# A change to a kernel

A Trainium2 kernel in raw Bass. Each change is traced through the code before it is run; then its result is given, and at the end why.

## The inputs

From the reference program:

~~~python
D_MODEL = 1024
BATCH = 1
SEQ = 512
DEPTH = 2
DEC_BATCH = 8
DEC_SEQ = 4
PAST_LEN = 2048
PAGE_SIZE = 128
HEAD_DIM = 64
N_Q_HEADS = 12
N_KV_HEADS = 4
GQA_GROUP = N_Q_HEADS // N_KV_HEADS
WINDOW = 128
Q_BLOCK = WINDOW
ROPE_THETA = 10000.0
CONV_CH = N_Q_HEADS * HEAD_DIM
CONV_W = 3
N_MEM = 256
N_X_HEADS = 4
X_DIM = N_X_HEADS * HEAD_DIM
D_FF = 4 * D_MODEL
N_MIXERS = 2
N_ATT_LAYERS = (DEPTH + 1) // 2
N_CONV_LAYERS = DEPTH // 2
ATT_IN = N_Q_HEADS * HEAD_DIM + 2 * N_KV_HEADS * HEAD_DIM + X_DIM
CONV_IN = 3 * CONV_CH + X_DIM
MIX_OUT = CONV_CH + X_DIM
EPS = 1e-6
NEG = -1e30
kernel_name = "hybrid_swa_sink_shortconv_memxattn_step"
_drawn_inputs = setup_inputs
def setup_inputs(seed: int = 0) -> dict:
    key = jax.random.key(seed)
    ks = jax.random.split(key, 24)
    f32 = jnp.float32
    def nrm(k, shape, scale=1.0):
        return jax.random.normal(k, shape, f32) * scale
    def gain(k, shape):
        return 1.0 + 0.05 * jax.random.normal(k, shape, f32)
    return {
        "x_prompt": nrm(ks[0], (BATCH, SEQ, D_MODEL)),
        "x_sample": nrm(ks[1], (DEC_BATCH, DEC_SEQ, D_MODEL)),
        "mem_prompt": nrm(ks[2], (BATCH, N_MEM, D_MODEL)),
        "cache_swa_k": nrm(ks[3], (N_ATT_LAYERS, DEC_BATCH, WINDOW, N_KV_HEADS, HEAD_DIM)),
        "cache_swa_v": nrm(ks[4], (N_ATT_LAYERS, DEC_BATCH, WINDOW, N_KV_HEADS, HEAD_DIM)),
        "state_conv": nrm(ks[5], (N_CONV_LAYERS, DEC_BATCH, CONV_W - 1, CONV_CH)),
        "cache_mem_k": nrm(ks[6], (DEPTH, DEC_BATCH, N_MEM, N_X_HEADS, HEAD_DIM)),
        "cache_mem_v": nrm(ks[7], (DEPTH, DEC_BATCH, N_MEM, N_X_HEADS, HEAD_DIM)),
        "norm_mix": gain(ks[8], (DEPTH, D_MODEL)),
        "w_in_att": nrm(ks[9], (N_ATT_LAYERS, D_MODEL, ATT_IN), D_MODEL ** -0.5),
        "q_norm_att": gain(ks[10], (N_ATT_LAYERS, HEAD_DIM)),
        "k_norm_att": gain(ks[11], (N_ATT_LAYERS, HEAD_DIM)),
        "sinks": nrm(ks[12], (N_ATT_LAYERS, N_Q_HEADS), 0.5),
        "w_in_conv": nrm(ks[13], (N_CONV_LAYERS, D_MODEL, CONV_IN), D_MODEL ** -0.5),
        "conv_w": nrm(ks[14], (N_CONV_LAYERS, CONV_W, CONV_CH), CONV_W ** -0.5),
        "norm_mem": gain(ks[15], (DEPTH, D_MODEL)),
        "w_mem_kv": nrm(ks[16], (DEPTH, D_MODEL, 2 * X_DIM), D_MODEL ** -0.5),
        "q_norm_x": gain(ks[17], (DEPTH, HEAD_DIM)),
        "k_norm_x": gain(ks[18], (DEPTH, HEAD_DIM)),
        "w_out": nrm(ks[19], (DEPTH, MIX_OUT, D_MODEL), MIX_OUT ** -0.5),
        "norm_mlp": gain(ks[20], (DEPTH, D_MODEL)),
        "w_up": nrm(ks[21], (DEPTH, D_MODEL, D_FF), D_MODEL ** -0.5),
        "w_down": nrm(ks[22], (DEPTH, D_FF, D_MODEL), D_FF ** -0.5),
    }
def setup_inputs(seed=0):
    import zlib
    import numpy as np
    out = dict(_drawn_inputs(seed))
    spreads = {}
    factors = {'q_norm_att': 5.609, 'sinks': 8.0, 'q_norm_x': 8.0}
    for name, (base, spread) in spreads.items():
        noise = np.random.default_rng([zlib.crc32(name.encode()), seed]).standard_normal(out[name].shape)
        drawn = base * np.exp(spread * noise) if base else spread * noise
        out[name] = __import__('jax').numpy.asarray(drawn.astype(out[name].dtype))
    for name, factor in factors.items():
        out[name] = (out[name] * factor).astype(out[name].dtype)
    return out
~~~

## The kernel

This version passes the check below. Parts that the changes do not touch are left out, as marked.

~~~python
from contextlib import ExitStack
import numpy as np
import concourse.bass as bass
from concourse import mybir
D = 1024
SEQ = 512
SB, ST = 8, 4
NS = SB * ST
NT = SEQ + NS
HALF = NT // 2
KC = D // 128
NMEM = 256
# ... lines 13 to 19 left out
QROW = 32
# ... lines 21 to 24 left out
DUO = 256
Q_MEM, Q_ATT, Q_OUT0 = 0, 2, 5
# ... lines 27 to 32 left out
C_HG = C_G + 48
# ... lines 34 to 36 left out
C_IDENT = C_SROW + 4
C_ONES = C_IDENT + 128
C_HEAD = C_ONES + 128
C_MASKP = C_HEAD + 128
C_MASKS = C_MASKP + 256
# ... lines 42 to 45 left out
C_N = C_ZERO + 1
def build_kernel(nc, xT, memT, wst, cst, rope, swakT, swav, xkT, xv, yT, o_kp, o_vp, o_cp, o_mk, o_mv,
# ... lines 48 to 51 left out
    def place(name, shape, dt=f32, at=None):
# ... lines 53 to 57 left out
        return nc.alloc_sbuf_tensor_at(name, shape, dt, offset=where), where
    X, _ = place("x_res", [128, KC, NT])
    act_hl, at_act = [], []
    for i in range(2):
        hi, where = place(f"act{i}_hi", [128, KC, NT], f32r)
        lo, _ = place(f"act{i}_lo", [128, KC, NT], f32r)
        act_hl.append((hi, lo))
# ... lines 65 to 75 left out
    NORM_TO = [0, 1, 1, 0]
    stage, _ = place("w_stage", [128, 2, KC, DUO])
    w_hi, at_whi = place("w_hi", [128, 2, KC, DUO], f32r)
    w_lo, at_wlo = place("w_lo", [128, 2, KC, DUO], f32r)
    wf_hl = [place(f"wf{i}", [128, 8, KC // 2, 128], f32r, at=w)[0] for i, w in enumerate((at_whi, at_wlo))]
# ... lines 81 to 93 left out
    con, _ = place("con", [128, C_N])
# ... lines 95 to 99 left out
    xrows = [place(f"xrows{l}", [128, 2, NXH * HD], at=at_tmp + b * NT * 4)[0] for l, b in enumerate((4, 1))]
# ... lines 101 to 105 left out
    XF_SIZE = (KC // 2) * HALF * 4
    xf_hl = [[place(f"xf{l}_{i}", [128, 4, KC // 2, HALF], f32r, at=at_act[1 - l] + i * KC * NT * 4)[0] for i in range(2)]
             for l in range(2)]
    xf2_hl = [place(f"xf2_{i}", [128, 3, KC // 2, HALF], f32r, at=at_x2 + 3 * XF_SIZE * i)[0] for i in range(2)]
    kxs = [place(f"kx{i}", [128, 2, 4, NMEM], at=w)[0] for i, w in enumerate((at_kt, at_vb))]
    vxs = [place(f"vx{i}", [128, 2, 4, NXH * HD], at=w)[0] for i, w in enumerate((at_kt, at_vb))]
# ... lines 112 to 118 left out
    with ExitStack() as ctx:
        def sem(name):
            return ctx.enter_context(nc.semaphore(name))
        zps = [ctx.enter_context(nc.psum_tensor(f"zps{i}", [128, 2, 512], f32)) for i in range(2)]
        tps = ctx.enter_context(nc.psum_tensor("tps", [128, 2, 512], f32))
        ops = ctx.enter_context(nc.psum_tensor("ops", [128, 2, 512], f32))
# ... lines 125 to 127 left out
        w_los = [sem(f"w_los{d}") for d in range(2)]
        z_full = [sem(f"z_full{s}") for s in range(2)]
        z_free = [sem(f"z_free{s}") for s in range(2)]
        ld = {n: sem("ld_" + n) for n in ("con", "con2", "mem0", "mem1", "x", "x1", "rope", "kt", "vb", "kx0", "kx1", "vx0", "vx1")}
# ... lines 132 to 151 left out
        g_s, g_max, g_exp, g_r, g_p, g_pv, g_t, g_pt, g_o, g_ohi, g_olo = (
            sem("g_" + s) for s in ("s", "max", "exp", "r", "p", "pv", "t", "pt", "o", "ohi", "olo"))
        qp_rdy, kt_new = sem("qp_rdy"), sem("kt_new")
        c_o, c_tail, c_read, c_hi, c_lo = (sem("c_" + s) for s in ("o", "tail", "read", "hi", "lo"))
# ... lines 156 to 158 left out
        ident = con[:, C_IDENT:C_IDENT + 128]
        ones = con[:, C_ONES:C_ONES + 128]
        headones = con[:, C_HEAD:C_HEAD + 128]
        eps = con[:, C_EPS:C_EPS + 1]
        def gain(norm, k):
            return con[:, C_G + 8 * norm + k:C_G + 8 * norm + k + 1]
        def hgain(i, a=0, b=128):
            return con[a:b, C_HG + i:C_HG + i + 1]
        def tap(j, c):
            return con[:, C_CW + 6 * j + c:C_CW + 6 * j + c + 1]
        def halves(ap2d):
            return ap2d.rearrange("p (h t) -> p h t", h=2)
        def zp(slot, n=HALF):
            return zps[slot][:, :, 0:n]
        def full(eng, q, p):
            eng.wait_ge(z_full[p % 2], q * 2 + (p // 2 + 1))
        def taken(eng, q, p):
            eng.wait_ge(z_free[p % 2], q * 2 + (p // 2 + 1))
# ... lines 177 to 192 left out
        def bank_b(n):
            return zps[n % 2][:, 0, 0:HALF]
        def bank_c(n):
            return zps[n % 2][:, 1, 0:HALF]
        def bank_a(n):
            return ops[:, n % 2, 0:HALF]
        def half_tmp(buf, i):
            return tmp[:, buf, i * HALF:(i + 1) * HALF]
# ... lines 201 to 231 left out
        GR = [("swa", 0, 0), ("swa", 0, 1), ("ss", 0, 0)] + [("swa", blk, hp) for blk in (1, 2) for hp in range(2)]
        GR += [("swa", 3, 0), ("sx", 0, 0), ("swa", 3, 1)] + [("xp", 0, hf) for hf in range(4)]
        G_L1 = len(GR)
        GR += [("sx", 1, 0)] + [("xp", 1, hf) for hf in range(4)]
        NGR = len(GR)
# ... lines 237 to 246 left out
        PAIR0 = [sum(pairs(i) for i in range(j)) for j in range(NGR + 1)]
        def scaled_by(j, u):
            return "pool" if GR[j][0] == "ss" or j >= G_L1 or u >= pairs(j) else "dve"
# ... lines 250 to 252 left out
        def score_cols(j, p, hf):
# ... lines 254 to 256 left out
            if j >= G_L1:
                return tps[:, hf, p * 256:p * 256 + w]
            return zps[(PAIR0[j] + p - PAIR0[1]) % 2][:, hf, 0:w]
# ... lines 260 to 268 left out
        for j, (kind, a, b) in enumerate(GR):
# ... lines 270 to 294 left out
        def out_of_banks(n):
            return (g_olo, lo_parts(n)) if n < P_L0 and PRODUCT[n][0] not in ROWS else (g_ohi, n + 1)
# ... lines 297 to 319 left out
        O0_READY = [lo_parts(max(n for n in range(P_L0) if k in product_chunks(n))) for k in range(KC)]
# ... lines 321 to 323 left out
        def at_s(j):
            return 4 + 3 * (j - G_L1)
        def slot(j):
            return j % 3 if j < G_L1 else j % 2 * 2
        L1 = range(G_L1, len(GR))
# ... lines 329 to 331 left out
        def _(sp):
# ... lines 333 to 336 left out
            def weights(q0, q1):
                with sp.Fori(q0, q1) as q:
                    for d in range(2):
                        sp.wait_ge(w_los[d], q)
# ... lines 341 to 352 left out
            weights(Q_ATT + 2, Q_OUT0 + 1)
# ... lines 354 to 360 left out
            weights(Q_OUT0 + 1, QUADS)
        @block.tensor
        def _(pe):
# ... lines 364 to 367 left out
            def panel(q, p, hi, lo, c0=0, c1=NT, ready=None, order=range(KC), between=None):
                d, slot, w = p // 2, p % 2, (p % 2) * 128
                if p % 2 == 0:
                    pe.wait_ge(w_los[d], q + 1)
                pe.wait_ge(z_free[slot], q * 2 + p // 2)
                parts = 2 if c1 - c0 > 512 else 1
                n = (c1 - c0) // parts
                for j, k in enumerate(order):
                    if ready is not None:
                        pe.wait_ge(*ready(j))
                    for i, (w_, r_) in enumerate(((w_hi, hi), (w_hi, lo), (w_lo, hi))):
                        for h in range(parts):
                            mm = pe.matmul(zps[slot][:, h, 0:n], w_[:, d, k, w:w + 128],
                                           r_[:, k, c0 + h * n:c0 + (h + 1) * n],
                                           start=(j == 0 and i == 0), stop=(j == KC - 1 and i == 2))
                    if j == KC - 1:
                        mm.then_inc(z_full[slot], 1)
                    if between is not None:
                        between(j, mm)
            def colsum(n, cols):
                if n in (3, 5):
                    pe.wait_ge(x_add, 7 * (n // 5 + 1))
                elif n == 2:
# ... lines 391 to 396 left out
                for h in range(parts):
                    mm = pe.matmul(tps[:, h, 0:w], ones, pacc[:, h * w:(h + 1) * w], start=True, stop=True)
                mm.then_inc(s_full, 1)
                tfree[0] = (s_sd, n)
            def headsum(n):
                pe.wait_ge(n_sq, n + 1)
                take(tfree)
                for h in range(2):
                    mm = pe.matmul(tps[:, h, 0:HALF], headones, tmp[:, n % 2, h * HALF:(h + 1) * HALF], start=True, stop=True)
                mm.then_inc(n_ms, 1)
                tfree[0] = (n_sd, n + 1)
            def memory_panel(l, p):
                d, tb, slot, q = p // 2, p % 2, p % 2, Q_MEM + l
                if p % 2 == 0 and (l, p) != (0, 0):
                    pe.wait_ge(w_los[d], q + 1)
                if (l, p) not in ((0, 0), (0, 1)):
                    pe.wait_ge(z_free[slot], q * 2 + p // 2)
                c = l * NMEM + tb * 128
                for k in range(KC):
# ... lines 416 to 419 left out
                    if (l, p) == (0, 0) and k == KC // 2:
                        pe.wait_ge(w_los[0], 1)
                    if p == 0:
                        pe.wait_ge(m_los[l], k + 1)
                    for i, (w_, r_) in enumerate(((w_hi, 0), (w_hi, 1), (w_lo, 0))):
                        mm = pe.matmul(zps[slot][:, 0, 0:256], act_hl[1][r_][:, k, c:c + 128], w_[:, d, k, :],
                                       start=(k == 0 and i == 0), stop=(k == KC - 1 and i == 2))
                mm.then_inc(z_full[slot], 1)
            def memory_sums():
                pe.wait_ge(m_sum, 3)
                for tb in range(2):
                    mm = pe.matmul(tps[:, tb, 0:1], msq[:, 0, tb * 128:(tb + 1) * 128], ones[:, 0:1], start=True, stop=True)
                mm.then_inc(s_full, 1)
                tfree[0] = (s_sd, 1)
            def turn_keys(m):
# ... lines 435 to 438 left out
                for c in range(2):
                    mm = pe.transpose(ops[:, tb, c * 128:(c + 1) * 128], key_normed(tb)[:, c * 128:(c + 1) * 128], ident)
                mm.then_inc(k_t, 1)
                ofree[0] = (mk_out, m + 1)
            def turn_v(c):
                taken(pe, Q_ATT + 2, 2 + c)
                take(ofree)
                for t in range(4):
                    pe.transpose(ops[:, 0, t * 128:(t + 1) * 128], z0[:, 10 + c, t * 128:(t + 1) * 128], ident)
                pe.transpose(ops[0:NS, 1, 0:128], z0[:, 10 + c, SEQ:NT], ident).then_inc(v_t, 1)
                ofree[0] = (v_out, 1 + c)
            def score_pair(j, p):
                kind, a, b = GR[j]
                n = PAIR0[j] + p - PAIR0[1]
                if j == 0 and p == 0:
                    take(ofree)
                    ofree[0] = (g_max, PAIR0[1])
                if 0 <= n < 2:
                    taken(pe, Q_OUT0 - 1, 2 + n)
                if n >= 2 and j < G_L1:
                    pe.wait_ge(g_max, PAIR0[j] + p - 1)
                if j >= G_L1 and p == 0:
                    take(tfree)
                if kind == "swa":
                    pe.wait_ge(r_out, 5 if j == 0 else 8)
                    for hf in range(2):
                        r = slice(64 * hf, 64 * hf + 64)
                        mm = pe.matmul(score_cols(j, p, hf), z0[r, 2 + b * 3 + p, a * 128:(a + 1) * 128],
                                       z0[r, b, max(a - 1, 0) * 128:(a + 1) * 128], start=True, stop=True)
                if kind == "xp":
                    pe.wait_ge(n_out, N_QX[a] + 2)
                    pe.wait_ge(mk_out, 4)
                    for hf in range(2):
                        r, t = slice(64 * hf, 64 * hf + 64), b % 2 * 2 + p
                        mm = pe.matmul(score_cols(j, p, hf), Zs[a][r, (8 if a == 0 else 0) + b // 2, t * 128:(t + 1) * 128],
                                       memk[r, a, b // 2, :], start=True, stop=True)
                if kind == "ss":
                    pe.wait_ge(kt_new, 2)
                    pe.wait_ge(qp_rdy, 1)
                    for hf in range(2):
                        for i in range(4):
                            mm = pe.matmul(score_cols(j, p, hf)[32 * i:32 * i + 32, :], qs[:, p, 4 * hf + i, :],
                                           kt[:, p, 4 * hf + i, :], start=True, stop=True)
                if kind == "sx":
                    pe.wait_ge(qp_rdy, 2 + a)
                    for hb in range(2):
                        pe.wait_ge(ld[f"kx{hb}"], 16 * (a + 1))
                        for hp in range(2):
                            for i in range(4):
                                mm = pe.matmul(score_cols(j, p, hb)[32 * i:32 * i + 32, :], (qpad0, qpad1)[a][:, hp, 4 * hb + i, :],
                                               kxs[hb][:, hp, i, :], start=(hp == 0), stop=(hp == 1))
                mm.then_inc(g_s, 1)
                if j >= G_L1:
                    tfree[0] = (g_max, PAIR0[j] + p + 1)
            def turn_pair(j, p):
# ... lines 494 to 497 left out
                if j >= G_L1 and p == 0:
                    take(tfree)
                n = PAIR0[j] + p
                if j < G_L1:
# ... lines 502 to 506 left out
                for i in range(2):
                    u = 2 * p + i
                    for t in range(width(j) // 128):
                        mm = pe.transpose(bank[:, t * 256 + i * 128:t * 256 + (i + 1) * 128], sm[slot(j)][:, u, t * 128:(t + 1) * 128], ident)
                    if GR[j][0] == "ss":
                        mm = pe.transpose(bank[0:NS, 256 + i * 128:256 + (i + 1) * 128], sm[slot(j)][:, u, 160:192], ident)
                mm.then_inc(g_t, 1)
                tfree[0] = (g_pt, n + 1)
            def values(j):
# ... lines 516 to 519 left out
                pe.wait_ge(g_pt, PAIR0[j + 1])
                pe.wait_ge(v_out, 2)
                if j == 0:
                    take(ofree)
                hp, half = (b, 0) if kind == "swa" else (b // 2, b % 2)
                key = (kind, a, hp)
                if kind == "ss":
                    values_ss()
                    return
                if half == 0 and prod_need[key] is not None:
                    pe.wait_ge(*out_of_banks(prod_need[key]))
                tiles = {"swa": [0] if a == 0 else [a - 1, a], "xp": range(2)}[kind]
                n = 128 * pairs(j)
                for i, t in enumerate(tiles):
                    for hf in range(2):
                        h = 2 * hp + hf
                        v = vp[:, t, h * 64:(h + 1) * 64] if kind == "swa" else memv[:, a, t, h * 64:(h + 1) * 64]
                        mm = pe.matmul(ops[64 * hf:64 * hf + 64, hp, half * 256:half * 256 + n], v,
                                       pt[:, j % 2, i, hf * n:(hf + 1) * n], start=(i == 0), stop=(i == len(tiles) - 1))
                if kind == "swa" or half == 1:
                    mm.then_inc(g_o, 1)
                if (kind, a, b) == ("swa", 1, 0):
                    turn_sample_rows()
                if (kind, a, b) == ("swa", 3, 1):
                    turn_rows(0)
            def values_ss():
                pe.wait_ge(ld["vb"], 16)
                if prod_need[PRODUCT[P_SS]] is not None:
                    pe.wait_ge(*out_of_banks(prod_need[PRODUCT[P_SS]]))
                for hp in range(2):
                    for hb in range(2):
                        c = hp * 256 + hb * 128
                        pe.matmul(ops[:, 0, c:c + 128], pts[0:NS, 1, c:c + 128], vn[0:NS, hp * 128:(hp + 1) * 128],
                                  start=True, stop=False, skip_group_check=True)
                        for i in range(4):
                            at = c + QROW * i
                            mm = pe.matmul(ops[32 * i:32 * i + 32, 0, c:c + 128], pts[:, 0, at:at + QROW],
                                           vb[:, 4 * hb + i, hp * 128:(hp + 1) * 128], start=False, stop=True, skip_group_check=True)
                mm.then_inc(g_o, 1)
            def turn_sample_rows():
                need = prod_need[("ss", 0, 0)]
                pe.wait_ge(*out_of_banks(P_SS))
                if need is not None:
                    pe.wait_ge(*out_of_banks(need))
                for hp in range(2):
                    for hb in range(2):
                        c = hp * 256 + hb * 128
                        mm = pe.transpose(ops[:, 1, c:c + 128], xrows[0][:, hp, hb * 128:(hb + 1) * 128], ident)
                mm.then_inc(g_o, 1)
            def values_sx(l):
                j, n = J_SX[l], P_ROWS[l]
                probs = (ptx, pt[:, j % 2])[l]
                pe.wait_ge(g_pt, PAIR0[j + 1])
                if prod_need[PRODUCT[n]] is not None:
                    pe.wait_ge(*out_of_banks(prod_need[PRODUCT[n]]))
                for hb in range(2):
                    pe.wait_ge(ld[f"vx{hb}"], 16 * (l + 1))
                    for i in range(4):
                        s_ = 4 * hb + i
                        for t in range(2):
                            mm = pe.matmul(ops[32 * i:32 * i + 32, 1 - l, hb * 256:(hb + 1) * 256],
                                           probs[:, t, s_ * QROW:(s_ + 1) * QROW], vxs[hb][:, t, i, :], start=(t == 0), stop=(t == 1))
                mm.then_inc(g_o, 1)
            def turn_rows(l):
                n = P_ROWS[l] + (2 if l == 0 else 1)
                pe.wait_ge(*out_of_banks(P_ROWS[l]))
                if prod_need[PRODUCT[n]] is not None:
                    pe.wait_ge(*out_of_banks(prod_need[PRODUCT[n]]))
                for hb in range(2):
# ... lines 589 to 597 stand in the diff
                            turn_v(1)
                        if 0 <= j - 2 < G_L1 and p < pairs(j - 2):
                            turn_pair(j - 2, p)
                    if 0 <= j - 3 < G_L1:
# ... lines 602 to 608 stand in the diff
            def panel_by_halves(q, p, hi, lo):
                d, slot, w = p // 2, p % 2, (p % 2) * 128
                pe.wait_ge(z_free[slot], q * 2 + p // 2)
                for h in range(2):
                    for k in range(KC):
                        for i, (w_, r_) in enumerate(((w_hi, hi), (w_hi, lo), (w_lo, hi))):
                            mm = pe.matmul(zps[slot][:, h, 0:HALF], w_[:, d, k, w:w + 128], r_[:, k, h * HALF:(h + 1) * HALF],
                                           start=(k == 0 and i == 0), stop=(k == KC - 1 and i == 2))
                    mm.then_inc((z_half, z_full[slot])[h], 1)
            def product(i, bank, l, begin, fresh, done, n=0):
                fw, fx = PRODUCTS[i]
                fw = fw[n % 2] if i == 1 else fw
                for a in range(KC // 2):
                    if fresh:
                        pe.wait_ge(x_los, 24 * l + 6 * a + X_STEP[i])
                    for j, (pw, px) in enumerate(((0, 0), (0, 1), (1, 0))):
                        mm = pe.matmul(bank, wf_hl[pw][:, fw, a, :], x_form(l, px, fx, a)[:, 0, :], start=(begin and a == 0 and j == 0),
                                       stop=(a == KC // 2 - 1 and j == 2), skip_group_check=True)
                mm.then_inc(done, 1)
            def product_1(q, l, u, n, fresh):
                pe.wait_ge(w_lo_a11, u + 1)
                if n < 2:
                    pe.wait_ge(z_free[n], q * 2)
                else:
                    pe.wait_ge(z_free[1], q * 2 + (n - 1))
                product(1, bank_b(n), l, True, fresh, prod[1], n)
            def product_5(q, l, u, n, fresh):
                pe.wait_ge(w_lo_s12, u + 1)
                if n < 2:
                    pe.wait_ge(z_free[n], q * 2)
                else:
                    pe.wait_ge(z_free[0], q * 2 + (n - 1))
                product(5, bank_c(n), l, True, fresh, prod[5])
            def product_6(l, u, n, fresh):
                pe.wait_ge(w_lo_s12, u + 1)
                pe.wait_ge(t1_out, u + 1)
                product(6, bank_b(n), l, False, fresh, prod[6])
            def product_2(q, l, u, n, fresh, early):
                pe.wait_ge(w_los[n % 2], q + (n // 2 + 1))
                if not early or n >= 2:
                    pe.wait_ge(c11_out, u - 1)
                product(2, bank_a(n), l, True, fresh, prod[2])
            def product_7(l, u, n, fresh):
                pe.wait_ge(w_lo_s34, u + 1)
                pe.wait_ge(u2_out, u + 1)
                product(7, bank_b(n), l, False, fresh, prod[7])
            def product_3(l, u, n, fresh):
                pe.wait_ge(u5_out, u + 1)
                product(3, bank_c(n), l, False, fresh, z_full[0])
            def product_4(l, u, n, fresh):
                pe.wait_ge(c22_out, u + 1)
                product(4, bank_b(n), l, False, fresh, z_full[1])
            def mlp_group(q, l, u0, early=False, fresh=False, stat=None):
                product_1(q, l, u0, 0, fresh)
                for n in range(4):
                    u, new = u0 + n, fresh and n == 0
                    if n == 0:
                        product_5(q, l, u, n, new)
                        product_6(l, u, n, new)
                        product_1(q, l, u + 1, n + 1, False)
                        product_7(l, u, n, new)
                    else:
                        product_6(l, u, n, new)
                        product_5(q, l, u, n, new)
                        product_7(l, u, n, new)
                        if n < 3:
                            product_1(q, l, u + 1, n + 1, False)
                    product_2(q, l, u, n, new, early)
                    product_3(l, u, n, new)
                    product_4(l, u, n, new)
                if stat:
                    colsum(stat, NT)
                for m in range(8):
                    if m == 0:
                        pe.wait_ge(z_free[1], q * 2 + 3)
                    if m == 7:
                        panel_by_halves(q + (2 + m // 4), m % 4, *act_hl[l])
                    else:
                        panel(q + (2 + m // 4), m % 4, *act_hl[l], ready=(lambda k: (u_lo, u0 * 2 + (k + 1))) if m == 0 else None)
            def mlp(q0, l, stat):
                mlp_group(q0, l, 16 * l, early=l == 0, fresh=True, stat=stat)
                with nc.Fori(1, GROUPS, engines=[mybir.EngineType.PE], hint_back_edge=True) as g:
                    mlp_group(g * 4 + q0, l, g * 4 + 16 * l)
            def normed(n):
                return lambda k: (a_los, 4 * n + k + 1)
            pe.wait_ge(ld["con2"], 16)
            for l in range(2):
                for p in range(4):
                    memory_panel(l, p)
                    if p == 3:
                        turn_keys(2 * l)
                    if (l, p) == (1, 0):
                        turn_keys(1)
            for i in range(12):
                panel(Q_ATT + i // 4, i % 4, *act_hl[0], ready=normed(0) if i == 0 else None)
                if i == 0:
                    turn_keys(3)
                    colsum(2, NT)
                if 1 <= i <= 10:
                    headsum(i - 1)
                if i == 10:
                    for p in range(pairs(0)):
                        score_pair(0, p)
# ... lines 712 to 718 stand in the diff
                    mm.then_inc(c_read, 1)
            for i in range(20):
                panel(Q_CONV + i // 4, i % 4, *act_hl[1], ready=normed(2) if i == 0 else None,
                      between=chunk_read if i == 19 else None)
                if i == at_s(J_SX[1]) + 5:
                    turn_rows(1)
                if i == 0:
                    colsum(4, NT)
                if i in (1, 2):
                    headsum(N_QX[1] + i - 1)
                for j in L1:
                    if i == at_s(j) + 2:
                        for p in range(pairs(j)):
                            turn_pair(j, p)
                    if i == at_s(j) + (4 if j == J_SX[1] else 3):
                        values(j)
                for j in L1:
                    if i == at_s(j):
                        for p in range(pairs(j)):
                            score_pair(j, p)
            out_proj(Q_OUT1, 1, lambda j: (c_lo, j + 1), O1_ORDER)
            mlp(Q_MLP1, 1, 5)
        @block.vector
        def _(dve):
            chained = [0]
            def link(ins):
                chained[0] += 1
                ins.then_inc(ch, 1)
                dve.wait_ge(ch, chained[0])
            def split_lo(q, d):
                dve.wait_ge(w_his[d], q + 1)
                dve.tensor_tensor(w_lo[:, d], stage[:, d], w_hi[:, d].bitcast(f32), ALU.subtract).then_inc(w_los[d], 1)
            def split_next(q, p):
                if p % 2 == 0 and next_duo(q, p):
                    split_lo(*next_duo(q, p))
            def lo_s12(u):
                dve.wait_ge(w_hi_s12, u + 1)
                dve.tensor_tensor(w_form(1, W_S1, 2), wsum[:, 0:2], w_form(0, W_S1, 2).bitcast(f32), ALU.subtract).then_inc(w_lo_s12, 1)
            def sums(q, u, n):
                d = n % 2
                dve.wait_ge(w_in[d], (q + n // 2) * 16 + 16)
                if not isinstance(u, int) or u > 0:
                    dve.wait_ge(w_lo_s12, u)
                    dve.wait_ge(w_sum34, u)
                dve.tensor_tensor(wsum[:, 0], w_block(d, 1, 0), w_block(d, 1, 1), ALU.add).then_inc(w_sum1, 1)
                dve.wait_ge(w_sum1, u + 1)
                dve.tensor_tensor(wsum[:, 1], wsum[:, 0], w_block(d, 0, 0), ALU.add).then_inc(w_sum12, 1)
                sums_34(u, n)
            def sums_34(u, n):
                d = n % 2
                if not isinstance(u, int) or u > 0:
                    dve.wait_ge(w_lo_s34, u)
                dve.tensor_tensor(wsum[:, 2], w_block(d, 0, 0), w_block(d, 1, 0), ALU.add)
                dve.wait_ge(w_sum12, u + 1)
                dve.tensor_tensor(wsum[:, 3], wsum[:, 1], w_block(d, 0, 1), ALU.add).then_inc(w_sum34, 1)
            def lo_s34(u):
                dve.wait_ge(w_hi_s34, u + 1)
                dve.tensor_tensor(w_form(1, W_S3, 2), wsum[:, 2:4], w_form(0, W_S3, 2).bitcast(f32), ALU.subtract).then_inc(w_lo_s34, 1)
            def lo_a11(u, n):
                dve.wait_ge(w_hi_a11, u + 1)
                dve.tensor_tensor(w_form(1, W_A11[n % 2])[:, 0], w_block(n % 2, 0, 0), w_form(0, W_A11[n % 2])[:, 0].bitcast(f32),
                                  ALU.subtract).then_inc(w_lo_a11, 1)
            def lo_a12_a22(q, n):
                d = n % 2
                dve.wait_ge(w_his[d], q + (n // 2 + 1))
                src = stage[:, d].rearrange("p (a b) (f n) -> p b f a n", b=2, f=2)[:, 1]
                dve.tensor_tensor(w_form(1, W_A12, 2), src, w_form(0, W_A12, 2).bitcast(f32), ALU.subtract).then_inc(w_los[d], 1)
            def take_scaled(q, p, out, cols=NT):
# ... lines 787 to 789 left out
                else:
                    ins = dve.tensor_tensor(out, zps[p % 2][:, 0, 0:cols], rstd[:, 0:cols], ALU.mult)
                ins.then_inc(z_free[p % 2], 1)
# ... lines 793 to 823 left out
            def norm_lo(n, k, norm):
                dve.wait_ge(a_his, 4 * n + k + 1)
                hi, lo = act_hl[NORM_TO[n]]
                dve.scalar_tensor_tensor(out=lo[:, k, :], in0=X[:, k, :], scalar=gain(norm, k),
                                         in1=hi[:, k, :].bitcast(f32), op0=ALU.mult, op1=ALU.subtract).then_inc(a_los, 1)
            def residual(q, m):
                p = m % 4
                full(dve, q + m // 4, p)
                dve.wait_ge(z_free[p % 2], (q + m // 4) * 2 + p // 2)
                dve.tensor_tensor(halves(X[:, m, :]), zp(p % 2), halves(X[:, m, :]), ALU.add).then_inc(z_free[p % 2], 1)
# ... lines 834 to 838 left out
            def max_pair(j, p):
                kind, w, b = GR[j][0], width(j), slot(j)
                if 0 < j < G_L1:
                    dve.wait_ge(g_s, PAIR0[j] + p + 1)
                elif p == 0:
                    dve.wait_ge(g_s, PAIR0[j + 1])
                before = j - 3 if j < G_L1 else max(j - 2, G_L1 - 1)
                if p == 0 and before >= 0:
                    dve.wait_ge(g_t, PAIR0[before + 1])
# ... lines 848 to 850 left out
                for hf in range(2):
                    u = unit(j, p, hf)
                    if kind == "swa":
                        mask = con[:, C_MASKP + 256 - w:C_MASKP + 256]
                    elif kind == "ss":
                        mask = con[:, C_MASKS:C_MASKS + 132]
                    else:
                        mask = con[:, C_ZERO:C_ZERO + 1].broadcast_to([128, w])
# ... lines 859 to 861 left out
                ins.then_inc(g_max, 1)
# ... lines 863 to 873 left out
            def product_lo(n):
# ... lines 875 to 877 left out
                hi, lo = act_hl[0]
                for dst, src in product_parts(n):
                    ins = dve.tensor_tensor(dst(lo, 0), src, dst(hi, 0).bitcast(f32), ALU.subtract)
                ins.then_inc(g_olo, 1)
            def attention_0():
                for j in range(1, G_L1 + 4):
                    if j == 2:
                        head_norm_out(N_QX[0] + 1)
                    if j == J_SS + 4:
                        split_lo(Q_OUT0, 0)
                    for p in range(3):
                        if j < G_L1 and p < pairs(j):
                            max_pair(j, p)
                        if p == 0 and j - 1 < G_L1 and j - 4 < J_LAST - 1:
                            invert(j - 1)
                            scale(j - 1)
                        if p == 1 and j - 1 < G_L1 and j - 4 >= J_LAST - 1:
                            invert(j - 1)
                            scale(j - 1)
                        if p == (0 if j - 4 >= J_LAST - 1 else 1) and 0 <= j - 4 < G_L1:
                            for n in products_at(j - 4):
                                product_lo(n)
            def raw_even(l, norm, a):
# ... lines 901 to 903 left out
                link(dve.tensor_scalar(x_tmp(a, T_Y), x[:, HALF:NT], gain(norm, 2 * a), None, ALU.mult))
                dve.scalar_tensor_tensor(out=x_tmp(a, T_D5), in0=x[:, 0:HALF], scalar=gain(norm, 2 * a), in1=x_tmp(a, T_Y),
                                         op0=ALU.mult, op1=ALU.subtract).then_inc(x_raw, 1)
            def raw_odd(l, norm, a):
                x0, x1, g0, g1 = X[:, 2 * a, :], X[:, 2 * a + 1, :], gain(norm, 2 * a), gain(norm, 2 * a + 1)
                dve.scalar_tensor_tensor(out=x_tmp(a, T_D7), in0=x1[:, HALF:NT], scalar=g1, in1=x_tmp(a, T_Y),
                                         op0=ALU.mult, op1=ALU.subtract).then_inc(x_raw, 1)
                dve.wait_ge(x_raw, 16 * l + 4 * a + 2)
                dve.scalar_tensor_tensor(out=x_tmp(a, T_D6), in0=x0[:, 0:HALF], scalar=g0, in1=x_tmp(a, T_D7),
                                         op0=ALU.mult, op1=ALU.add).then_inc(x_raw, 1)
                dve.wait_ge(x_raw, 16 * l + 4 * a + 3)
                dve.scalar_tensor_tensor(out=x_tmp(a, T_T4), in0=x1[:, 0:HALF], scalar=g1, in1=x_tmp(a, T_D6),
                                         op0=ALU.mult, op1=ALU.subtract).then_inc(x_raw, 1)
            def form_lo(l, norm, a, step):
                dve.wait_ge(x_his, 24 * l + 6 * a + step)
                by2 = (lambda t: t.rearrange("p (f t) -> p f t", f=2))
                f, n, src, by = {1: (X_B11, 1, X[:, 2 * a, 0:HALF].unsqueeze(1), gain(norm, 2 * a)),
# ... lines 921 to 932 left out
            def out_proj(q0, l, norm):
                u0 = 16 * l
                for m in range(8):
                    if m < 6:
                        split_next(q0 + m // 4, m % 4)
                    if m == 4:
                        sums(q0 + 2, u0, 0)
                    residual(q0, m)
                    taken(dve, q0 + m // 4, m % 4)
                    a = m // 2
                    if m % 2 == 0:
                        raw_even(l, norm, a)
                    else:
                        raw_odd(l, norm, a)
                    for step in (X_EVEN, X_ODD)[m % 2]:
                        form_lo(l, norm, a, step)
                        if m == 7 and step == 3:
                            lo_s34(u0)
                    if 1 <= m < 6:
                        add_square(l, m)
                    if m == 6:
                        lo_a11(u0, 0)
                        lo_s12(u0)
                        lo_a11(u0 + 1, 1)
            def hidden_lo(l, u, m):
                dve.wait_ge(u_hi, u + 1)
                hi, lo = act_hl[l]
                dve.tensor_tensor(lo[:, m, :], tmp[:, 3 + m % 2, :], hi[:, m, :].bitcast(f32),
# ... lines 961 to 965 left out
            def take_c12(q, u, n):
                dve.wait_ge(u2_out, u + 1)
                dve.wait_ge(z_full[0], q * 2 + (n + 1))
                dve.tensor_tensor(half_tmp(0, 1), bank_c(n), u2_buf(n), ALU.add).then_inc(z_free[0], 1)
# ... lines 970 to 979 left out
            def mean_square(n):
                dve.wait_ge(s_full, n)
                dve.tensor_scalar(halves(tmp[:, 0, :]), tps[:, :, 0:HALF], 1.0 / D, EPS, ALU.mult, ALU.add).then_inc(s_sd, 1)
# ... lines 983 to 985 left out
            def last_residual(q, m, y0):
                p = m % 4
                for h in range(2):
                    c = slice(h * HALF, (h + 1) * HALF)
# ... lines 990 to 993 left out
                    dve.tensor_tensor(tmp[:, 0, c], zps[p % 2][:, h, 0:HALF], rstd[:, c], ALU.mult).then_inc(y_mul, 1)
                    dve.wait_ge(y_mul, y0 + (m + 1 + h))
                    dve.tensor_tensor(X[:, m, c], tmp[:, 0, c], X[:, m, c], ALU.add).then_inc(y_half, 1)
            def mlp_group(q, l, u0, y0, stat=None, then=None, more=True, last=False):
# ... lines 998 to 1030 left out
                for m in range(8):
                    if m < 6:
                        split_next(q + (2 + m // 4), m % 4)
                    elif m == 6 and more:
# ... lines 1035 to 1038 left out
                    elif m == 6:
# ... lines 1040 to 1045 left out
                    dve.tensor_tensor(X[:, m, :], tmp[:, 0, :], X[:, m, :], ALU.add).then_inc(z_free[p % 2], 1)
                    dve.wait_ge(z_free[p % 2], (q + (2 + m // 4)) * 2 + (p // 2 + 1))
# ... lines 1048 to 1055 left out
            def memory_lo(l, k):
                cols = slice(l * NMEM, (l + 1) * NMEM)
                dve.wait_ge(m_hi, KC * l + k + 1)
                dve.scalar_tensor_tensor(out=act_hl[1][1][:, k, cols], in0=memx[:, k, :], scalar=gain(4 + l, k),
                                         in1=act_hl[1][0][:, k, cols].bitcast(f32), op0=ALU.mult,
                                         op1=ALU.subtract).then_inc(m_los[l], 1)
            dve.wait_ge(ld["con"], 16)
# ... lines 1063 to 1065 left out
            for half, made, done in ((0, w_his_half, w_los_half), (1, w_his[0], w_los[0])):
                dve.wait_ge(made, 1)
                c = slice(half * 4, half * 4 + 4)
                dve.tensor_tensor(w_lo[:, 0, c], stage[:, 0, c], w_hi[:, 0, c].bitcast(f32), ALU.subtract).then_inc(done, 1)
            link(dve.tensor_scalar(nsink[:, :], con[:, C_SINK:C_SINK + 16], -1.0, None, ALU.mult))
            for i, n in enumerate((4, 2, 1)):
# ... lines 1072 to 1112 left out
            out_proj(Q_OUT0, 0, 2)
            mlp(Q_MLP0, 0, 3, (2, 1))
            def mixer_lo(n):
# ... lines 1116 to 1118 left out
                dve.tensor_tensor(act_hl[1][1][:, c, :], src, act_hl[1][0][:, c, :].bitcast(f32), ALU.subtract).then_inc(c_lo, 1)
            for i in range(20):
# ... lines 1121 to 1129 left out
                else:
# ... lines 1131 to 1135 left out
                    if what == 1:
                        if c < 2:
                            link(dve.memset(vconv[:, c, 0:2], 0.0))
                        if c == 0:
                            link(dve.tensor_copy(sconv[:, :, :, 0:2], con[:, C_ST:C_ST + 96].rearrange(
# ... lines 1141 to 1168 left out
            out_proj(Q_OUT1, 1, 3)
            mlp(Q_MLP1, 1, 5, None)
        @block.scalar
        def _(act):
# ... lines 1173 to 1175 left out
            def split_hi(q, d, first=False):
                act.wait_ge(w_in[d], q * 16 + 16)
                if not first:
                    act.wait_ge(z_full[1], q * 2 + (d - 1))
                copy(w_hi[:, d], stage[:, d]).then_inc(w_his[d], 1)
# ... lines 1181 to 1189 left out
            def root_tokens(n, cols):
                src, dst = tps[:, :, 0:HALF], halves(tmp[:, 2, :])
                root(src, dst, D, s_full, n, s_sd, (s_rstd, n))
            def root_heads(n):
                src, dst = tps[:, :, 0:HALF], halves(tmp[:, 2, :])
# ... lines 1195 to 1200 left out
            def norm_hi(n, k, norm):
                copy(act_hl[NORM_TO[n]][0][:, k, :], X[:, k, :], scale=gain(norm, k)).then_inc(a_his, 1)
            def exp_pair(j, p):
                b, w = slot(j), width(j) + (first_sink(j) is not None)
                act.wait_ge(g_max, PAIR0[j] + p + 1)
# ... lines 1206 to 1211 left out
            def probs_out(j, p):
                kind, n = GR[j][0], PAIR0[j] + p
# ... lines 1214 to 1219 left out
                elif j == J_SX[0]:
                    ins = copy(ptx[:, :, :], bank)
                elif width(j) == 128:
# ... lines 1223 to 1226 left out
            def product_out(n):
# ... lines 1228 to 1237 left out
                for dst, src in product_parts(n):
                    ins = copy(dst(act_hl[0][0], 0) if n < P_L0 else dst(ocross, 6), src)
# ... lines 1240 to 1244 left out
            def attention_0():
                for j in range(1, G_L1 + 4):
                    if j == 1:
                        turned_v(1)
                    if 0 <= j - 4 < G_L1:
                        for n in products_at(j - 4):
                            product_out(n)
                    for p in range(3):
                        if 0 <= j - 2 < G_L1 and p < pairs(j - 2):
                            probs_out(j - 2, p)
                        if j < G_L1 and p < pairs(j):
                            exp_pair(j, p)
            def form_hi(l, norm, a, step):
# ... lines 1258 to 1262 left out
                f, n, src, by = {1: (X_B11, 1, X[:, 2 * a, 0:HALF].unsqueeze(1), gain(norm, 2 * a)),
# ... lines 1264 to 1273 left out
            def out_proj(q0, l, norm):
                for m in range(8):
                    if m < 6:
                        split_next(q0 + m // 4, m % 4)
                    if m == 7:
                        hi_s34(q0 + 2, 16 * l, 0)
                    taken(act, q0 + m // 4, m % 4)
                    if m == 7:
                        copy_t1(16 * l, 0, l == 0)
                    for step in (X_EVEN, X_ODD)[m % 2]:
                        form_hi(l, norm, m // 2, step)
                    if m == 6:
                        hi_a11(q0 + 2, 16 * l, 0)
                        hi_s12(q0 + 2, 16 * l, 0)
                        hi_a11(q0 + 2, 16 * l + 1, 1)
                    if m < 7:
                        square_x(l, m)
            def hi_s12(q, u, n):
                act.wait_ge(w_sum12, u + 1)
                if n == 0:
                    act.wait_ge(z_full[1], q * 2 - 1)
# ... lines 1295 to 1298 left out
            def hi_s34(q, u, n):
                act.wait_ge(w_sum34, u + 1)
                if n == 0:
                    act.wait_ge(z_full[1], q * 2)
                else:
                    act.wait_ge(z_full[0], q * 2 + n)
                copy(w_form(0, W_S3, 2), wsum[:, 2:4]).then_inc(w_hi_s34, 1)
            def hi_a11(q, u, n):
                act.wait_ge(w_in[n % 2], (q + n // 2) * 16 + 16)
                if n < 2:
                    act.wait_ge(z_full[1], q * 2 - 1)
# ... lines 1310 to 1312 left out
            def hi_a12_a22(q, u, n):
# ... lines 1314 to 1316 left out
                act.wait_ge(z_full[1], q * 2 + n)
# ... lines 1318 to 1329 left out
            def copy_u2(q, u, n):
                if n >= 2:
                    act.wait_ge(z_free[0], q * 2 + (n - 1))
                else:
                    act.wait_ge(z_free[0], q * 2)
                act.wait_ge(prod[6], u + 1)
                copy(u2_buf(n), bank_b(n)).then_inc(u2_out, 1)
            def squared_1(q, u, h, n, early):
                if not early or n >= 1:
                    act.wait_ge(u_lo, h - 1)
                act.wait_ge(z_free[0], q * 2 + (n + 1))
# ... lines 1341 to 1343 left out
            def hidden_1_hi(l, u, n):
                act.wait_ge(u_sq, u + 1)
                copy(act_hl[l][0][:, 2 * n, :], tmp[:, 3, :]).then_inc(u_hi, 1)
            def relu_21(q, h, n, early):
                if not early or n >= 1:
                    act.wait_ge(u_lo, h)
                act.wait_ge(z_full[1], q * 2 + (n + 1))
                act.activation(half_tmp(4, 0), bank_b(n), ACT.Relu, scale=-1.0).then_inc(z_free[1], 1)
            def square_21(q, u, n):
                act.wait_ge(z_free[1], q * 2 + (n + 1))
                act.activation(half_tmp(4, 0), half_tmp(4, 0), ACT.Square).then_inc(u_sq2, 1)
            def hidden_2_hi(q, l, u, n):
                act.wait_ge(h2_out, u + 1)
                act.wait_ge(u_sq2, u + 1)
                copy(act_hl[l][0][:, 2 * n + 1, :], tmp[:, 4, :]).then_inc(u_hi, 1)
            def mlp_group(q, l, u0, early=False, stat=False, then=None, last=False, more=True):
                for n in range(4):
# ... lines 1361 to 1387 left out
                    else:
# ... lines 1389 to 1391 left out
                        copy(w_hi[:, 0], stage[:, 0]).then_inc(w_his[0], 1)
# ... lines 1393 to 1402 left out
                for m in range(8):
                    if m < 6:
                        split_next(q + (2 + m // 4), m % 4)
                    elif m == 6 and more:
# ... lines 1407 to 1409 left out
                    elif m == 6:
# ... lines 1411 to 1417 left out
                    elif last:
                        for h in range(2):
                            c = slice(h * HALF, (h + 1) * HALF)
# ... lines 1421 to 1428 left out
            def memory_hi(l, k):
                copy(act_hl[1][0][:, k, l * NMEM:(l + 1) * NMEM], memx[:, k, :], scale=gain(4 + l, k)).then_inc(m_hi, 1)
            act.dma_start(con[:, 0:C_IDENT], cst[:, 0:C_IDENT]).then_inc(ld["con"], 16)
# ... lines 1432 to 1437 left out
            def take_memory(l, p):
# ... lines 1439 to 1441 left out
                if p >= 2:
                    copy(memv[:, l, tb, :], zps[tb][:, 0, 0:256], scale=mst[:, 2 + tb:3 + tb]).then_inc(z_free[tb], 1)
# ... lines 1444 to 1446 left out
                copy(key_raw(tb), zps[tb][:, 0, 0:256], scale=mst[:, 2 + tb:3 + tb]).then_inc(z_free[tb], 1)
# ... lines 1448 to 1465 left out
            act.wait_ge(ld["con"], 16)
# ... lines 1467 to 1470 left out
            act.dma_start(con[:, C_IDENT:C_N], cst[:, C_IDENT:C_N]).then_inc(ld["con2"], 16)
# ... lines 1472 to 1474 left out
            copy(w_hi[:, 0, 0:4], stage[:, 0, 0:4]).then_inc(w_his_half, 1)
            copy(w_hi[:, 0, 4:8], stage[:, 0, 4:8]).then_inc(w_his[0], 1)
# ... lines 1477 to 1531 left out
            out_proj(Q_OUT0, 0, 2)
            mlp(Q_MLP0, 0, (2, 1), False)
            def mixer_hi(n):
# ... lines 1535 to 1539 left out
                copy(act_hl[1][0][:, c, :], oconv[:, c, :] if c < 6 else ocross[:, c - 6, :]).then_inc(c_hi, 1)
# ... lines 1541 to 1567 left out
            out_proj(Q_OUT1, 1, 3)
# ... lines 1569 to 1571 left out
        def _(pool):
# ... lines 1573 to 1598 left out
            def scale(j):
# ... lines 1600 to 1608 left out
                if kind == "ss":
                    link(ins)
                    for u in range(2 * pairs(j)):
                        own = sm[at][:, u, 128:132].unsqueeze(1).broadcast_to([128, SB, ST])
                        blk = con[:, C_BLK + u % 2 * SB:C_BLK + (u % 2 + 1) * SB].unsqueeze(2).broadcast_to([128, SB, ST])
# ... lines 1614 to 1645 left out
            for j in range(G_L1):
# ... lines 1647 to 1652 left out
                if j == J_SS + 2:
                    pool.wait_ge(win_out, 32)
                    pool.wait_ge(g_s, PAIR0[J_SS + 1])
# ... lines 1656 to 1661 left out
            pool.wait_ge(z_full[1], (Q_CONV - 2) * 2)
# ... lines 1663 to 1683 left out
def kernel(**inputs):
# ... lines 1685 to 1712 left out
    con = np.zeros((128, C_N), np.float32)
    norms = [x["norm_mix"][0], x["norm_mix"][1], x["norm_mlp"][0], x["norm_mlp"][1], x["norm_mem"][0], x["norm_mem"][1]]
    for i, g in enumerate(norms):
        con[:, C_G + 8 * i:C_G + 8 * i + 8] = g.reshape(KC, 128).T
    heads = [x["q_norm_att"][0], x["k_norm_att"][0], x["q_norm_x"][0], x["q_norm_x"][1], x["k_norm_x"][0], x["k_norm_x"][1]]
    for i, g in enumerate(heads):
        con[:, C_HG + i] = np.tile(g, 2)
    con[:, C_CW:C_CW + 18] = x["conv_w"][0].reshape(3, CONVC, 128).transpose(2, 0, 1).reshape(128, 18)
    con[:, C_SINK:C_SINK + 12] = x["sinks"][0][None, :]
    p = np.arange(128)
    own = p % QROW < WROW
    row = p[own] % QROW // ST
    for u in range(4):
        con[own, C_SROW + u] = x["sinks"][0].reshape(NKV, GRP)[u // 2 * 2 + row // GRP, row % GRP]
    con[:, C_IDENT:C_IDENT + 128] = np.eye(128)
    con[:, C_ONES:C_ONES + 128] = 1.0
    con[:, C_HEAD:C_HEAD + 128] = p[:, None] // HD == p[None, :] // HD
    key = np.arange(256)[None, :]
    con[:, C_MASKP:C_MASKP + 256] = np.where((key > p[:, None]) & (key <= p[:, None] + 128), 0.0, NEG / SCALE)
    t, key = (p % ST)[:, None], np.arange(132)[None, :]
    con[:, C_MASKS:C_MASKS + 132] = np.where((key > t) & (key <= t + 128), 0.0, NEG / SCALE)
    for half in range(2):
        con[:, C_BLK + half * SB:C_BLK + (half + 1) * SB] = p[:, None] // QROW + 4 * half == np.arange(SB)[None, :]
    con[:, C_ST:C_ST + 96] = x["state_conv"][0].reshape(SB, 2, CONVC, 128).transpose(3, 2, 0, 1).reshape(128, 96)
    con[:, C_EPS] = EPS
# ... lines 1738 to 1747 left out
    feeds = {
        "xT": feat(np.concatenate([x["x_prompt"][0], x["x_sample"].reshape(NS, D)])),
        "memT": feat(x["mem_prompt"][0]), "wst": wst, "cst": con, "rope": rope,
# ... lines 1751 to 1763 left out
    for name, shape in outs.items():
# ... lines 1765 to 1778 left out
~~~

## The check

Each version is built for the chip and then run in the instruction-level simulator with its race detector on. The run must end, and the outputs must be finite and agree with the reference within bounds. A version can fail by a data race, a semaphore race, a deadlock, NaN or inf, wrong values, a read of memory that it has not written, or a refusal by the build. The simulator fills memory that was never written with NaN and refuses most reads of bytes that still belong to an earlier tile.

## Change 1, to the kernel above

~~~diff
--- before.py
+++ after.py
@@ -589,9 +589,24 @@
                     for c in range(2):
                         mm = pe.transpose(ops[:, l, c * 256 + hb * 128:c * 256 + (hb + 1) * 128], xrows[l][:, hb, c * 128:(c + 1) * 128], ident)
                 mm.then_inc(g_o, 1)
+            def out_chunk(k):
+                if k == 0:
+                    pe.wait_ge(w_los[0], Q_OUT0 + 1)
+                    pe.wait_ge(z_free[0], Q_OUT0 * 2)
+                    pe.wait_ge(g_max, PAIR0[G_L1])
+                pe.wait_ge(g_olo, O0_READY[k])
+                hi, lo = act_hl[0]
+                for i, (w_, r_) in enumerate(((w_hi, hi), (w_hi, lo), (w_lo, hi))):
+                    for h in range(2):
+                        mm = pe.matmul(zps[0][:, h, 0:HALF], w_[:, 0, k, 0:128], r_[:, k, h * HALF:(h + 1) * HALF],
+                                       start=(k == 0 and i == 0), stop=(k == KC - 1 and i == 2))
+                if k == KC - 1:
+                    mm.then_inc(z_full[0], 1)
             def attention_0():
                 for j in range(1, G_L1 + 3):
                     for p in range(3):
+                        if j >= G_L1 and p < (2, 2, 1)[j - G_L1]:
+                            out_chunk(2 * (j - G_L1) + p)
                         if j < G_L1 and p < pairs(j):
                             score_pair(j, p)
                         if j == 1 and p == 0:
@@ -602,7 +617,10 @@
                         values(j - 3)
             def out_proj(q0, l, ready, order):
                 for m in range(8):
-                    if m == 0:
+                    if m == 0 and l == 0:
+                        for k in (5, 6, 7):
+                            out_chunk(k)
+                    elif m == 0:
                         panel(q0, 0, *act_hl[l], ready=ready, order=order)
                     else:
                         panel(q0 + m // 4, m % 4, *act_hl[l])
@@ -712,7 +730,7 @@
                 if i == 11:
                     turn_v(0)
             attention_0()
-            out_proj(Q_OUT0, 0, lambda k: (g_olo, O0_READY[k]), range(KC))
+            out_proj(Q_OUT0, 0, None, None)
             mlp(Q_MLP0, 0, 3)
             def chunk_read(k, mm):
                 if k < EARLY:
~~~

### Trace

1. The diff, in order.
   - Hunk 1 adds `out_chunk(k)`: waits on `w_los[0]`, `z_free[0]`, `g_max` and `g_olo`; six matmuls into `zps[0][:, h, 0:HALF]` from `w_hi`/`w_lo` duo 0 and `act_hl[0]`; at k = 7 one increment of `z_full[0]`.
   - The same hunk calls it in PE's `attention_0` for j >= `G_L1`, at each p ahead of that p's turn, and ahead of that trip's values.
   - Hunk 2 makes m = 0 of `out_proj` with l = 0 the chunks 5, 6, 7.
   - Hunk 3 passes `None, None` for `ready` and `order`.

2. Which chunks run, and when? `GR` holds 3 + 4 + 3 + 4 = 14 groups before layer 1, so `G_L1` = 14 and the loop runs j = 1..16. With `(2, 2, 1)[j - 14]`, j = 14 gives chunks 0 and 1, j = 15 gives 2 and 3, and j = 16 gives 2*2+0 = 4. `out_proj` adds 5, 6, 7. Each of the eight appears once in ascending order, with start only at k = 0, i = 0 and stop only at k = 7, i = 2. The trip p = 2 adds nothing and never indexes past the tuple.

3. Same arithmetic as the old panel? For NT = 544 the old panel has parts = 2 and n = 272 = `HALF`, w = 0 and d = 0. The operands `w_[:, 0, k, 0:128]` and `r_[:, k, h*272:(h+1)*272]` match it. Each half occupies 1088 bytes, inside its 2 KiB bank. `ready=None` and `order=None` reach only the branch that `m == 0 and l == 0` bypasses; the other panels pass neither argument.

4. Are the weights there? The old panel waited `w_los[0]` for q+1 = 6, and `out_chunk` waits `Q_OUT0 + 1` = 6. DVE gives it in `split_lo(Q_OUT0, 0)` at its j = `J_SS + 4` = 6, well before the groups on which PE depends at j = 14. `split_lo` needs `w_his[0]` = 6. ACT's printed `attention_0` contains no split, so that copy belongs to the earlier, omitted part, since DVE already had to receive it during attention.

5. Can ACT overwrite duo 0 while the longer accumulation is open? The next write of `w_hi[:, 0]` is for q = 6, d = 0, and `split_hi` waits `z_full[1]` for 12 - 1 = 11. `z_full[1]` reaches 10 with the attention panels and 11 only when panel m = 1 ends. PE issues that panel after chunk 7, and the Trainium skill's TensorE page says matmuls complete in program order. `w_lo` follows `w_his`. Duo 0 is held long enough.

6. Is `zps[0]` free at chunk 0? Layer 0 scores from group 1 on use `zps[(PAIR0[j] + p - PAIR0[1]) % 2]`, so both slots hold scores until the last pair of group 13. All of these are issued by PE j = 13, and out chunks start at j = 14. The readers are DVE's `max_pair`, one `g_max` per pair. The wait `g_max >= PAIR0[14]` asks for every one. Score reuse of these banks is itself guarded only by `g_max`, so later exp work uses `sm`, not these banks. `z_free[0] >= 10` covers the last projection panel in slot 0 (q = 4, p = 2: 8 + 2 = 10). Scores do not increment `z_free`. Both kinds of earlier user are closed.

7. Does an open group in `zps[0]` get disturbed between chunks? Between k = 1 and k = 7 PE runs turns and values. `values` writes `ops`. The bank choice in `turn_pair` is in omitted lines; the printed `tfree[0] = (g_pt, n + 1)` ties it to the free state that `headsum` uses for `tps`. The score function uses `tps` only from layer 1 on, so nothing printed points a turn at `zps`. By the Trainium skill's PSUM page, a start clears written bits only over its own bank and quadrants, so starts in `ops` or `tps` leave both `zps[0]` banks accumulating.

8. Could chunk 0 at j = 14 deadlock on `g_max`? It needs DVE's `max_pair(13, 1)`, in DVE trip 13. That trip waits `g_s` for the pairs of group 13, issued at PE j = 13, and `g_t` for before = 13 - 3 = 10, from `turn_pair(10)` at PE j = 12. It also runs `invert(12)` and `scale(12)`, which need exp of group 12 on ACT trip 12. All come from PE trips up to 13.

9. Could a `g_olo` wait need PE work placed after it? Query columns `2 + b*3 + p` put hp = 0 in chunks 0..2 and hp = 1 in 3..5; the cross products fill 6 and 7. The last self-attention group is index 9, swa(3, 1). Its `values(9)` is issued at PE j = 12, its `product_out` is at ACT trip 13, and its `product_lo` at DVE trip 13. The ss rows are turned by `turn_sample_rows` after values(3), at PE j = 6. So chunks 0..4 need only work PE issued by trip 12, plus the trip 13 dependencies of step 8. `product_chunks` itself is omitted, but the printed layouts agree with this.

10. Does ACT's trip 13 wait on PE trip 14 before giving product 9? It calls `product_out` for `products_at(9)` first, before `probs_out(11)` and `exp_pair(13)`. `probs_out(11)` needs `turn_pair(11)`, at PE j = 13. No cycle forms.

11. What of the chunks that need late values? Chunk 6 waits for the xp pair ending at group 11 and the turned sx rows; chunk 7 for group 13. `values(13)` is at PE j = 16, after chunk 4 and before `out_proj`. Chunks 5, 6, 7 stand after it. Had chunk 7 been in trip 16 it would have blocked on its own engine; the tuple's final 1 keeps it out.

12. Is the data in `act_hl[0]` complete at each read? `O0_READY[k]` is `lo_parts` of the greatest product touching chunk k, the same threshold as the old `ready`. `product_lo` reads hi while forming lo, so `g_olo` also follows the hi write. Products still in flight write other chunks by that definition. All of these increments come from DVE in order.

13. Do the counters downstream stay right? `z_full[0]` gets one increment for the product, reaching 11, which `residual(q0, 0)` waits for through `full`. Panel m = 1 waits `z_free[1] >= 10`, and its bank's score readers are covered by the earlier `g_max` wait. Panel m = 2 waits `z_free[0] >= 11`, given only after residual 0.

14. Weighing: the riskiest new access is the first write to `zps[0]` at j = 14 while the softmax pipeline drains. `pe.wait_ge(g_max, PAIR0[G_L1])` closes it, and the 2, 2, 1 placement keeps `g_olo` waits behind their producers. The residual doubt is the omitted turn bank and the omitted chunk lists. The forecast is a pass.

Verdict before the run: it passes the check (chance of passing: 90 in 100).

### Result

The version passed the check. It also gave the right result on a Trainium2 chip.

## Why change 1 passed

A near version failed with a data race:

~~~text
PsumBankConflict: PSUM bank conflict (core 0): DVE READ(zps0) and the earlier PE WRITE(zps0) both use PSUM bank 0, partitions 0-31, and nothing orders them: the earlier instruction is PE instruction #823 and engine DVE is only synchronized with PE instructions through #822.
Prior Instruction I-1123 :  PE Matmult out=[dt.float32@zps0_set+256:[[1024, 128], [1, 256]]] in=[dt.float32@con_78_set+472:[[974, 128], [1, 256]], dt.float32@con_78_set+88:[[974, 128], [1, 128]]] start_tensor_calc=True stop_tensor_calc=True tile_size=(128, 128) tile_position=(0, 0) 
[cut]
~~~

From that version to this one:

~~~diff
--- before.py
+++ after.py
@@ -590,11 +590,22 @@
                         mm = pe.transpose(ops[:, l, c * 256 + hb * 128:c * 256 + (hb + 1) * 128], xrows[l][:, hb, c * 128:(c + 1) * 128], ident)
                 mm.then_inc(g_o, 1)
-            def keep_active():
-                pe.matmul(zps[0][:, 0, 256:512], ident, con[:, C_MASKP:C_MASKP + 256], start=True, stop=True)
+            def out_chunk(k):
+                if k == 0:
+                    pe.wait_ge(w_los[0], Q_OUT0 + 1)
+                    pe.wait_ge(z_free[0], Q_OUT0 * 2)
+                    pe.wait_ge(g_max, PAIR0[G_L1])
+                pe.wait_ge(g_olo, O0_READY[k])
+                hi, lo = act_hl[0]
+                for i, (w_, r_) in enumerate(((w_hi, hi), (w_hi, lo), (w_lo, hi))):
+                    for h in range(2):
+                        mm = pe.matmul(zps[0][:, h, 0:HALF], w_[:, 0, k, 0:128], r_[:, k, h * HALF:(h + 1) * HALF],
+                                       start=(k == 0 and i == 0), stop=(k == KC - 1 and i == 2))
+                if k == KC - 1:
+                    mm.then_inc(z_full[0], 1)
             def attention_0():
                 for j in range(1, G_L1 + 3):
                     for p in range(3):
-                        if j > 1 and p == 0:
-                            keep_active()
+                        if j >= G_L1 and p < (2, 2, 1)[j - G_L1]:
+                            out_chunk(2 * (j - G_L1) + p)
                         if j < G_L1 and p < pairs(j):
                             score_pair(j, p)
@@ -607,5 +618,8 @@
             def out_proj(q0, l, ready, order):
                 for m in range(8):
-                    if m == 0:
+                    if m == 0 and l == 0:
+                        for k in (5, 6, 7):
+                            out_chunk(k)
+                    elif m == 0:
                         panel(q0, 0, *act_hl[l], ready=ready, order=order)
                     else:
@@ -717,5 +731,5 @@
                     turn_v(0)
             attention_0()
-            out_proj(Q_OUT0, 0, lambda k: (g_olo, O0_READY[k]), range(KC))
+            out_proj(Q_OUT0, 0, None, None)
             mlp(Q_MLP0, 0, 3)
             def chunk_read(k, mm):
~~~

The easiest break is the first write to `zps[0]` in trip 14: `score_cols` has been placing layer 0 scores there, and DVE reads them in `max_pair`. `pe.wait_ge(g_max, PAIR0[G_L1])` holds chunk 0 until all those pairs are read. After that no score read of `zps[0]` remains. The next printed DVE read is in `residual(q0, 0)`, which waits through `full` for `z_full[0]` = 11, raised by the last matmul of chunk 7. `z_free[0]` >= 10 covers the last projection panel.

The near version had no such wait. `keep_active()` wrote `zps[0][:, 0, 256:512]` at p = 0 of every trip after the first, with no wait and no increment, while scores were still being read. The message shows that write: a Matmult into `zps0_set+256` with two `con` operands, PE instruction #823, while DVE was synchronized only through #822. The DVE reader is likely `max_pair`; the message's remainder is cut. Other columns did not help, because the conflict is per bank: the message names bank 0, partitions 0-31, and the Trainium skill's PSUM page guards by bank and quadrant.

The deciding rule comes from the message and that page; the ordering comes from the code.

Liveness also holds: chunks 0 to 4 need value products only up to group 9, and chunk 7 comes after `values(13)`.

The trace in hindsight. Step 6 decided it, with step 13 for the read that follows. One clause is false: step 11 says that the tuple's final 1 keeps chunk 7 out of trip 16. The call passes 2*2 + p with p at most 2, so it could never reach 7; the final 1 keeps out chunks 5 and 6. Chunk 7 is issued only by the (5, 6, 7) loop in `out_proj`. Recounted: `G_L1` = 14; calls 2, 2, 1, then 5, 6, 7; weights at 6; ACT's next duo 0 copy at `z_full[1]` = 11; `before` = 10; `values(9)` in PE trip 12 and `values(13)` in trip 16; `z_full[0]` = 11 for residual 0. Step 4 (ACT's earlier copy), step 7 (the bank of `turn_pair`) and step 9 (`product_chunks`) rested partly on left-out lines. The passing run settles those doubts for the simulator: no conflict or deadlock appeared there. The correct chip result is separate evidence. Step 11's blocked placement of chunk 7 is not run.

To carry over. When PE work is moved early into a PSUM bank that still serves a softmax pipeline, check by whole bank, not by column, that PE waits for the last score reader and that the next reader waits for the new write. Then check that each chunk's producers are not issued later on PE itself.
